# A change to a kernel

A Trainium2 kernel in raw Bass. Each change is traced through the code before it is run; then its result is given, and at the end why.

## The inputs

From the reference program:

~~~python
D_MODEL = 1024
BATCH = 1
SEQ = 1024
DEPTH = 2
GRID_W = 64
CTX_LEN = 256
N_EVEN = (DEPTH + 1) // 2
N_ODD = DEPTH // 2
D_FF = -(-(8 * D_MODEL) // (3 * 256)) * 256
NORM_EPS = 1e-6
D_HY = D_MODEL // 2
HY_ORDER = 2
HY_SHORT = 3
HY_EMB = 33
HY_BANDS = (HY_EMB - 1) // 2
HY_FILTER_ORDER = 64
HY_FAST_DECAY = 0.3
HY_SLOW_DECAY = 1.5
HY_TARGET = 1e-2
MLA_HEADS = 8
MLA_NOPE = 64
MLA_ROPE = 32
MLA_V = 64
MLA_Q_RANK = 384
MLA_KV_RANK = 256
MLA_SCALE = (MLA_NOPE + MLA_ROPE) ** -0.5
ROPE_AXIS = MLA_ROPE // 2
ROPE_BASE = 10000.0
Q_BLOCK = 128
EVEN_IN = (HY_ORDER + 1) * D_HY + MLA_Q_RANK + MLA_KV_RANK + MLA_ROPE
EVEN_MIX = D_HY + MLA_HEADS * MLA_V
D_RNN = 1280
RG_BLOCKS = 10
RG_BW = D_RNN // RG_BLOCKS
RG_CONV = 4
RG_C = 8.0
kernel_name = 'hybrid_hyena_mla_rglru_flow_block'
~~~

## The kernel

This version passes the check below. Parts that the changes do not touch are left out, as marked.

~~~python
import math
from contextlib import ExitStack, contextmanager
import numpy as np
import concourse.bass as bass
from concourse import mybir
F32 = mybir.dt.float32
F32R = mybir.dt.float32r
ACT = mybir.ActivationFunctionType
ALU = mybir.AluOpType
AX_X = mybir.AxisListType.X
P = 128
D = 1024
KT = D // P
LAT, CTX = 1024, 256
T = LAT + CTX
NT = T // P
# ... lines 17 to 21 left out
D_HY = 512
CT = D_HY // P
Q_RANK, KV_RANK, ROPE = 384, 256, 32
NOPE, VD, HEADS = 64, 64, 8
QD = NOPE + ROPE
LT = (Q_RANK + KV_RANK) // P
MLA_SCALE = QD ** -0.5
D_RNN = 1280
RT = D_RNN // P
HID_F = 64
EMB = 33
GRID_W = 64
# ... lines 34 to 46 left out
TAB = _n * P
# ... lines 48 to 50 left out
BASE = 16512
C0 = 0
SS0 = 2000
WS = KT * P
W0 = SS0 + T
S0 = W0 + 2 * WS
X0 = S0 + 4 * WS
H0 = X0 + KT * T
R0 = H0 + 2 * KT * T
END = (229368 - BASE) // 32 * 8
# ... lines 61 to 79 left out
    _p.w0, _p.a0, _p.last = _w, _a, _p is PHASES[-1]
# ... lines 81 to 84 left out
class Steps:
    def __init__(self, eng, sem):
        self.eng, self.sem, self.n, self.extra = eng, sem, 0, 0
    def __call__(self, ins, lag=0):
        self.n += 1
        ins.then_inc(self.sem, 1)
        if self.n > lag:
            self.eng.wait_ge(self.sem, self.extra + (self.n - lag))
    def settle(self):
        self.eng.wait_ge(self.sem, self.extra + self.n)
    @contextmanager
    def loop(self, count, per):
        before = self.n
        with self.eng.Fori(0, count) as i:
            self.extra = i * per
            yield i
        assert self.n == before + per, (self.n - before, per)
        self.extra, self.n = 0, before + count * per
class Kernel:
    def __init__(self, nc, ctx, dram):
        self.nc, self.ctx, self.d, self.placed = nc, ctx, dram, {}
        self.bank = ctx.enter_context(nc.psum_tensor("bank", [P, 8, BANK], F32))
# ... lines 107 to 115 left out
        self.ident, self.ones, self.mods, self.coef = c["ident"], c["ones"], c["mods"], c["coef"]
        self.gains, self.ada_b, self.cc, self.silu_c = c["gains"], c["ada_b"], c["cc"], c["silu_c"]
# ... lines 118 to 128 left out
        self.rstd_ready, self.bc_full, self.rr_ready = self.sem("rstd_ready"), self.sem("bc_full"), self.sem("rr_ready")
# ... lines 130 to 139 left out
        self.hy_gate = self.at("h_gate", H0, [P, CT, T])
        self.hy_spec = self.at("h_spec", H0 + 5120, [P, 14, D_HY])
        self.hy_tf = self.at("h_tf", H0 + 12288, [P, TAB])
        self.hy_landed, self.hy_spec_in, self.hy_gate_in = self.sem("y_landed"), self.sem("y_spec_in"), self.sem("y_gate_in")
        self.m_landed, self.m_folded = self.sem("m_landed"), self.sem("m_folded")
    def at(self, name, word, shape, dt=F32):
        key = (word, tuple(shape), str(dt))
        if key not in self.placed:
            self.placed[key] = self.nc.alloc_sbuf_tensor_at(name, shape, dt, offset=BASE + 4 * word)
        return self.placed[key]
    def sem(self, name):
        return self.ctx.enter_context(self.nc.semaphore(name))
# ... lines 152 to 158 left out
def load_weights(k, e, ph):
    with e.Fori(0, ph.pairs - 1 if ph.last else ph.pairs) as i:
        load_next(k, e, i + ph.w0)
def full(use):
    return use + 2
def split_hi(k, e, s, pair, sem, count):
    e.wait_ge(k.w_full[s], pair * 16 + 16)
    e.wait_ge(sem, count)
    e.activation(k.w_hi[s][:, :], k.w[s][:, :], ACT.Copy).then_inc(k.split_hi[s], 1)
# ... lines 168 to 171 left out
def product(k, e, s, out, kt, rhs, tokens, at=0, stride=P, first=True, last=True, ready=None, base=0):
    for kk in range(kt):
# ... lines 174 to 178 left out
        for n, (w, x) in enumerate(passes):
            for c, m in CHUNKS[tokens]:
                mm = e.matmul(out[:, c:c + m], w[:, c1:c1 + P], x[:, c:c + m],
                              start=(first and kk == 0 and n == 0), stop=(last and kk == kt - 1 and n == 2))
    return mm
FIRST_ORDER = [(kk, s) for kk in range(KT - 2) for s in range(2)] + [(kk, s) for s in range(2) for kk in (KT - 2, KT - 1)]
def first_pair(k, e, pair, use, rhs, tokens, ready, base):
# ... lines 186 to 188 left out
    for kk, s in FIRST_ORDER:
# ... lines 190 to 194 left out
        for n, (w, x) in enumerate(passes):
            for c, m in CHUNKS[tokens[s]]:
                mm = e.matmul(k.acc[s][:, c:c + m], w[:, c1:c1 + P], x[:, c:c + m],
                              start=(kk == 0 and n == 0), stop=(kk == KT - 1 and n == 2))
        if kk == KT - 1:
            mm.then_inc(k.acc_full[s], 1)
def item(k, e, s, pair, use, rhs, tokens, ready=None, base=0):
# ... lines 202 to 204 left out
NORM_TILES = [NT, NT, NT, LAT // P]
class Norm:
    def __init__(self, k, n):
# ... lines 208 to 214 stand in the diff
    def tensor(self, k, e):
        if k.sqs:
            e.wait_ge(k.ss_done, k.sqs)
        for j in range(self.tiles):
            mm = e.matmul(k.bank[:, 6, j:j + 1], k.ss[:, j * P:(j + 1) * P], k.ones[:, 0:1], start=True, stop=True)
        mm.then_inc(k.stat_full, 1)
        e.wait_ge(k.rstd_ready, self.n + 1)
        for c, (c0, n) in enumerate(self.chunks):
            if c == 2:
                e.wait_ge(k.rr_ready, self.bcs + 1)
            for j in range(c0 // P, (c0 + n) // P):
                at = j * P - c0
                mm = e.matmul(k.bank[:, 7 - c % 2, at:at + P], k.rstd[:, j:j + 1].to_broadcast([P, P]), k.ident[:, :],
# ... lines 228 to 238 stand in the diff
            e.tensor_tensor(k.h_lo[:, kk, 0:self.tokens], self.xr[:, kk % 2, 0:self.tokens],
                            k.h_hi[:, kk, 0:self.tokens].bitcast(F32), ALU.subtract).then_inc(k.h_ready, 1)
        for kk in range(KT):
            if kk >= 2:
                low(kk - 2)
                e.wait_ge(k.h_ready, self.h_base + kk - 1)
            e.tensor_tensor(self.xr[:, kk % 2, 0:self.tokens], k.x[:, kk, 0:self.tokens], self.rr[:, 0:self.tokens],
                            ALU.mult).then_inc(k.xr_ready, 1)
# ... lines 247 to 258 stand in the diff
                at = (n * 2 + who) * 2 * KT + kk
                half = self.xr[:, kk % 2, c0:c1]
                ins = e.activation(half, half, ACT.Identity, scale=k.coef_a(n, who, kk), bias=k.coef_b(n, who, kk))
            ins.then_inc(k.h_mid, 1)
# ... lines 263 to 329 stand in the diff
                scale = mods[:, 24 * n + 8:24 * n + 16, who]
                a = k.coef[:, (n * 2 + who) * 16:(n * 2 + who) * 16 + 8]
# ... lines 332 to 337 stand in the diff
    def sub(o, a, b, lag=0):
        steps(e.tensor_tensor(o, a, b, ALU.subtract), lag)
    def fma(o, a, c, b, op=ALU.add, lag=0):
        steps(e.scalar_tensor_tensor(out=o, in0=a, scalar=c, in1=b, op0=ALU.mult, op1=op), lag)
# ... lines 342 to 373 left out
    steps(e.scalar_tensor_tensor(out=y[:, 2], in0=x[:, 1], scalar=-0.5, in1=x[:, 0], op0=ALU.mult, op1=ALU.add))
# ... lines 375 to 377 left out
def forward(e, k, tab, xh, r, spread, re, im):
    c = TF[r]
    tile = [tab[:, (c + n) * P:(c + n + 1) * P] for n in range(2 if len(spread) == 1 else 3)]
# ... lines 381 to 388 left out
def inverse(e, tab, ys, r, pos, ct, out):
    c = TI[r]
    re, im = (ys[:, 2 * pos + n, ct * P:(ct + 1) * P] for n in range(2))
    if r in (0, 6):
        e.matmul(out, re, tab[:, (c + 1) * P:(c + 2) * P], start=True, stop=False)
        return e.matmul(out, im, tab[:, c * P:(c + 1) * P], start=False, stop=True)
    e.matmul(out, re, tab[:, (c + 1) * P:(c + 3) * P], start=True, stop=False)
    return e.matmul(out, im, tab[:, c * P:(c + 2) * P], start=False, stop=True)
def prologue(k):
    nc, d = k.nc, k.d
    Q = H0
    hw = k.at("hw", Q, [P, NT, D_HY])
    xh = k.at("f_xh", Q + 5120, [P, 12, D_HY])
    spec = k.at("f_spec", Q + 11264, [P, 14, D_HY])
    tab = k.at("f_tab", Q + 18432, [P, TAB])
    win = k.at("window", Q + 20864, [P, NT, D_HY])
# ... lines 405 to 422 stand in the diff
    MAGIC = 1.5 * 2.0 ** 23
    PI = float(np.nextafter(np.float32(math.pi), np.float32(0)))
    landed, w3_landed, mm_full, arg_ready = k.sem("f_landed"), k.sem("f_w3_landed"), k.sem("f_sums"), k.sem("f_arg")
    sin_ready, steps_sem, tile_full, hw_ready = k.sem("f_sin"), k.sem("f_steps"), k.sem("f_tile"), k.sem("f_hw")
    xh_ready, spec_full, spec_read, stored = k.sem("f_xh"), k.sem("f_spec"), k.sem("f_spec_read"), k.sem("f_stored")
    silu_ready, ident_landed, padded = k.sem("silu_ready"), k.sem("ident_landed"), k.sem("silu_padded")
    npos = {"lat": len(ORDER_LAT), "ctx": len(ORDER_CTX)}
    jobs = [("lat", 0), ("ctx", 0), ("lat", 1), ("ctx", 1)]
    before = [sum(npos[p] for p, _ in jobs[:j]) for j in range(5)]
    with nc.Block() as block:
        @block.sync
        def _(e):
            e.dma_start(zin[0:EMB, :], d["filter_z"]).then_inc(landed, 16)
            e.dma_start(w12[0:EMB, 0:HID_F], d["hy_w1"]).then_inc(landed, 16)
            e.dma_start(w12[0:HID_F, HID_F:2 * HID_F], d["hy_w2"]).then_inc(landed, 16)
            e.dma_start(k.mlp[0:HID_F, :], d["mlp"]).then_inc(landed, 16)
            e.dma_start(k.cc[:, :], d["cc"]).then_inc(vectors_landed, 16)
            e.dma_start(lam[:, :], d["rg_lam"]).then_inc(vectors_landed, 16)
            e.dma_start(k.c["pick"][:, :], d["pick"]).then_inc(vectors_landed, 16)
            e.dma_start(w3[0:HID_F, :], d["hy_w3"]).then_inc(w3_landed, 16)
# ... lines 443 to 452 stand in the diff
            e.wait_ge(others, 16 * len(names))
        @block.tensor
        def _(e):
            for s in range(2):
                e.sem_inc(k.acc_free[s], 1)
                e.sem_inc(k.acc_full[s], 1)
            e.wait_ge(landed, 64)
            for c, n in CHUNKS[T]:
                mm = e.matmul(k.acc[0][0:HID_F, c:c + n], w12[0:EMB, 0:HID_F], zin[0:EMB, c:c + n], start=True, stop=True)
            mm.then_inc(mm_full, 1)
# ... lines 463 to 465 left out
            for c, n in CHUNKS[T]:
                mm = e.matmul(k.acc[0][0:HID_F, c:c + n], w12[0:HID_F, HID_F:2 * HID_F], tmp[0:HID_F, c:c + n],
                              start=True, stop=True)
            mm.then_inc(mm_full, 1)
            e.wait_ge(sin_ready, 2)
            e.wait_ge(w3_landed, 16)
            for order in range(2):
                for t in range(NT):
# ... lines 474 to 482 stand in the diff
                    part = jobs[j][0]
                    e.wait_ge(xh_ready, j + 1)
                    residues, spread = (ORDER_LAT, SPREAD_LAT) if part == "lat" else (ORDER_CTX, SPREAD_CTX)
                    for pos, r in enumerate(residues):
                        g = before[j] + pos
                        if g >= 2:
# ... lines 489 to 497 stand in the diff
            e.wait_ge(acts, 2)
            setup(e.tensor_scalar(sp[:, 0:20], lam[:, :], -1.0, 0.0, ALU.mult, ALU.max))
            setup(e.tensor_scalar(sp[:, 40:60], sp[:, 20:40], 1.0, None, ALU.add))
# ... lines 501 to 504 left out
            steps = Steps(e, steps_sem)
            def reduce_angle(sums, n):
                rows = slice(0, HID_F)
                e.wait_ge(mm_full, n + 1)
                steps(e.tensor_scalar(arg[rows, :], sums[rows, 0:T], k.mlp[rows, n:n + 1], k.mlp[rows, 2:3], ALU.add, ALU.mult))
# ... lines 510 to 518 left out
            for order in range(2):
                for t in range(NT):
                    g = order * NT + t
                    e.wait_ge(tile_full, g + 1)
                    e.tensor_tensor(hw[:, t, :], k.bank[:, 6 + g % 2, :], win[:, t, :], ALU.mult).then_inc(hw_ready, 1)
                e.wait_ge(hw_ready, (order + 1) * NT)
                e.wait_ge(bias_landed, 16)
                for centre, n in ((M_LAT // 2, N_LAT), (M_LAT + M_CTX // 2, N_CTX)):
                    steps(e.scalar_tensor_tensor(out=hw[0:1, centre, :], in0=bias_row[0:1, order * D_HY:(order + 1) * D_HY],
                                                 scalar=1.0 / n, in1=hw[0:1, centre, :], op0=ALU.mult, op1=ALU.add), 1)
                steps.settle()
                j = 2 * order
                if not j:
                    e.wait_ge(k.ss_done, KT)
                if j:
                    e.wait_ge(spec_full, before[j])
                    e.wait_ge(stored, 16 * j)
                butterfly_lat(e, steps, hw[:, 0:M_LAT], xh, spec[:, 0:10])
                e.sem_inc(xh_ready, 1)
# ... lines 538 to 545 stand in the diff
            e.wait_ge(padded, 1)
            e.activation(k.silu_c[:, :].rearrange("p (k w) -> p k w", w=32)[:, :, 0:2],
                         k.cc[:, :].rearrange("p (k w) -> p k w", w=2), ACT.Silu).then_inc(silu_ready, 1)
# ... lines 549 to 553 left out
            for n in range(2):
                e.wait_ge(arg_ready, n + 1)
                e.activation(tmp[0:HID_F, :], arg[0:HID_F, :], ACT.Sin).then_inc(sin_ready, 1)
                e.wait_ge(x_landed, 16)
                for kk in range(n * KT // 2, (n + 1) * KT // 2):
                    if kk >= 2:
                        e.wait_ge(k.ss_done, kk - 1)
# ... lines 561 to 567 stand in the diff
                    g = before[j] + pos
# ... lines 569 to 585 stand in the diff
                e.wait_ge(k.sq_ready, kk + 1)
                e.tensor_tensor(k.ss[:, :], k.ss[:, :], sq[:, kk % 2, :], ALU.add).then_inc(k.ss_done, 1)
                e.wait_ge(k.ss_done, kk + 1)
    k.sqs += KT
def even_in(k):
    nc, d, ph = k.nc, k.d, PH["ev_in"]
    norm = Norm(k, 0)
    lat = k.at("lat", R0, [P, LT, T])
# ... lines 594 to 600 stand in the diff
    with nc.Block() as block:
        @block.sync
        def _(e):
# ... lines 604 to 610 stand in the diff
                    item(k, e, s, i + (w0 + 1), i + (a0 + 1), k.rhs_h, T)
        @block.scalar
# ... lines 613 to 619 stand in the diff
                e.activation(uc[:, s, :], k.acc[s][:, 0:T], ACT.Identity, scale=taps[:, i * 2 + s, 1:2],
                             bias=k.hy_b[:, bass.ds(i * 2 + s, 1)]).then_inc(centre, 1)
            with e.Fori(0, HP) as i:
                for s in range(2):
                    split_hi(k, e, s, i + (w0 + 1), k.acc_full[s], full(i + a0))
                    centres(i, s)
            for j in range(LT + 1):
                s, pair = j % 2, HP + j // 2
                if pair + 1 < ph.pairs:
                    split_hi(k, e, s, w0 + pair + 1, k.acc_full[s], full(a0 + pair))
                e.wait_ge(k.acc_full[s], full(a0 + pair))
                if j < LT:
                    e.activation(lat[:, j, :], k.acc[s][:, 0:T], ACT.Copy).then_inc(k.acc_free[s], 1)
                else:
# ... lines 634 to 643 stand in the diff
                    e.wait_ge(centre, i * 2 + (s + 1))
                    n = 0
                    for a, b in ((0, LAT), (LAT, T)):
# ... lines 647 to 655 left out
                    e.wait_ge(k.acc_free[s], i + (a0 + 2))
                    e.sem_inc(done, 1)
            for pair in range(HP + 1, ph.pairs):
# ... lines 659 to 664 stand in the diff
            e.wait_ge(k.xr_ready, norm.h_base + KT)
            latent_inputs(k, e)
            with e.Fori(0, HP) as i:
                for s in range(2):
                    e.wait_ge(done, i * 2 + (s + 1))
                    e.dma_start(d["u"][i * 2 + s], uc[:, s, :]).then_inc(stored, 16)
                    e.wait_ge(stored, i * 32 + (16 * s + 16))
                    e.sem_inc(uc_free, 1)
# ... lines 673 to 681 left out
    for kk in range(3):
        e.tensor_scalar(k.wq[:, kk, :], k.wq[:, kk, :], k.g_lat[:, kk:kk + 1], None, ALU.mult).then_inc(k.m_folded, 1)
    for kk in range(2):
        e.tensor_scalar(k.wkv[:, kk, :], k.wkv[:, kk, :], k.g_lat[:, 3 + kk:4 + kk], None, ALU.mult).then_inc(k.m_folded, 1)
def latents(k):
    nc, d = k.nc, k.d
    lat = k.at("lat", R0, [P, LT, T])
    rope = k.at("rope", R0 + 6400, [P, T])
    kT = k.at("kT", H0, [P, HEADS, T])
    qT = k.at("qT", H0 + 10240, [P, HEADS, T])
    v = k.at("v", X0, [P, NT, HEADS * VD])
    wq, wkv, gq, gk, cos = k.wq, k.wkv, k.gq, k.gk, k.cos
    sin = k.at("sin", R0 + 7680, [P, NT, ROPE])
    sqc = k.at("sqc", S0, [P, 2, LT, P])
    at = R0 + 8000
    assert at + 4488 <= END
# ... lines 698 to 706 left out
    t1 = k.at("rot1", S0 + 1280, [P, HEADS, ROPE])
    t2 = k.at("rot2", S0 + 1536, [P, HEADS, ROPE])
    sin_landed, sq_ready = k.sem("m_sin"), k.sem("m_sq")
    sums, trq_full, trk_full = k.sem("m_sums"), k.sem("m_trq"), k.sem("m_trk")
    ms, sd, hsq, hss, hsd, vout, tok = (k.sem("m_" + n) for n in ("ms", "sd", "hsq", "hss", "hsd", "v", "tok"))
    q_out, k_out = k.sem("m_q_out"), k.sem("m_k_out")
    steps_sem = k.sem("m_steps")
# ... lines 714 to 717 left out
    turned = lambda s, half: k.bank[0:QD, 4 * s + 2 * half:4 * s + 2 * half + 2, :].rearrange("p b (h c) -> p b h c", c=P)
    tokens = lambda a, t: a[0:QD, :, t * P:(t + 1) * P].rearrange("p (b h) c -> p b h c", b=2)
    with nc.Block() as block:
# ... lines 721 to 725 left out
        def _(e):
            def products(t):
                s, cols = t % 2, slice(t * P, (t + 1) * P)
                if t >= 2:
                    e.wait_ge(q_out, t - 1)
                for half in range(2):
                    for kk in range(3):
                        e.matmul(k.bank[:, 4 * s + half, 0:HH * QD], lat[:, kk, cols],
                                 wq[:, kk, half * HH * QD:(half + 1) * HH * QD], start=(kk == 0), stop=(kk == 2))
                if t >= 2:
                    e.wait_ge(k_out, t - 1)
                for half in range(2):
                    for kk in range(2):
                        e.matmul(k.bank[:, 4 * s + 2 + half, :], lat[:, 3 + kk, cols],
                                 wkv[:, kk, half * 512:(half + 1) * 512], start=(kk == 0), stop=(kk == 1))
                e.transpose(k.bank[:, 4 * s + 1, 384:384 + ROPE], rope[0:ROPE, cols], k.ident[0:ROPE, 0:ROPE])
                e.wait_ge(sq_ready, t + 1)
                for kk in range(LT):
                    c = 384 if kk < 3 else 386
                    mm = e.matmul(k.bank[:, 4 * s, c:c + 1], sqc[:, s, kk, :], k.ones[:, 0:1],
                                  start=kk in (0, 3), stop=kk in (2, 4))
                mm.then_inc(sums, 1)
            def turn(t):
                s = t % 2
                e.wait_ge(tok, t + 1)
                e.wait_ge(vout, t + 1)
                for h in range(HEADS):
                    mm = e.transpose(k.bank[0:QD, 4 * s + h // 4, (h % 4) * P:(h % 4 + 1) * P], qb[:, s, h, :], k.ident[:, :])
                mm.then_inc(trq_full, 1)
                for h in range(HEADS):
                    mm = e.transpose(k.bank[0:QD, 4 * s + 2 + h // 4, (h % 4) * P:(h % 4 + 1) * P], kb[:, s, h, :],
                                     k.ident[:, :])
                mm.then_inc(trk_full, 1)
# ... lines 759 to 765 left out
        def _(e):
            def square(t):
                if t >= 2:
                    e.wait_ge(sums, t - 1)
                e.activation(sqc[:, t % 2, :, :], lat[:, :, t * P:(t + 1) * P], ACT.Square).then_inc(sq_ready, 1)
            def queries_out(t):
                e.wait_ge(trq_full, t + 1)
                e.activation(tokens(qT, t), turned(t % 2, 0), ACT.Copy).then_inc(q_out, 1)
            square(0)
            square(1)
            for t in range(NT):
# ... lines 777 to 785 left out
                e.activation(v[:, t, :].rearrange("p (b h c) -> p b h c", b=2, c=VD), kvps(s)[:, :, :, NOPE:],
                             ACT.Copy, scale=st[:, 5:6]).then_inc(vout, 1)
# ... lines 788 to 793 left out
        def _(e):
            steps = Steps(e, steps_sem)
            def keys_out(t):
                e.wait_ge(trk_full, t + 1)
                e.tensor_copy(tokens(kT, t), turned(t % 2, 1)).then_inc(k_out, 1)
            for t in range(NT):
                s = t % 2
                q, kk_, kr = qb[:, s, :, :], kb[:, s, :, :], k.bank[:, 4 * s + 1, 384:384 + ROPE]
                e.wait_ge(sums, t + 1)
# ... lines 803 to 832 left out
                for x, out, tmp1, tmp2, n in ((q[:, :, NOPE:QD], q[:, :, NOPE:QD], t1[:, :, :], t2[:, :, :], HEADS),
# ... lines 834 to 836 left out
                    for a in range(2):
                        pick = lambda y, b: y.rearrange("p h (g c) -> p h g c", g=2)[:, :, :, 8 * b:8 * b + 8]
# ... lines 839 to 842 left out
                e.tensor_copy(kk_[:, :, NOPE:QD], kout[:, :, :].to_broadcast([P, HEADS, ROPE])).then_inc(tok, 1)
            keys_out(NT - 1)
def attention(k):
# ... lines 846 to 857 left out
    DEPTH = 7
# ... lines 859 to 901 left out
    with nc.Block() as block:
        @block.sync
        def _(e):
            e.wait_ge(hi_ready, 2 * HEADS)
            e.wait_ge(lo_ready, 2 * HEADS)
            e.dma_start(k.hy_tf[:, :], d["tab_f"]).then_inc(k.hy_landed, 16)
# ... lines 908 to 936 left out
        def _(e):
            def scores(h, j):
                e.wait_ge(hi_ready, 2 * h + 2)
                if h or j >= 8:
                    e.wait_ge(mx_done, h * NT + j)
# ... lines 942 to 944 left out
                for c, m in CHUNKS[T] if j < 8 else [(LAT, CTX)]:
                    out = c if j < 8 else 0
                    mm = e.matmul(score_sums(h, j)[:, out:out + m], q, k_hi[h % 2][0:QD, c:c + m], start=True, stop=True)
                mm.then_inc(s_full, 1)
# ... lines 949 to 952 left out
            def spread(h, p):
                e.wait_ge(mx_done, h * NT + 2 * p + 2 if h or p == 4 else 8)
                out = free_slot(row_slot[h, p])
                for n in range(2):
                    j = 2 * p + n
                    mm = e.matmul(out[:, n * P:(n + 1) * P], mx[:, h % 2, j:j + 1].to_broadcast([P, P]), ident_r[:, :],
                                  start=True, stop=True)
                mm.then_inc(slot_full, 1)
            def transposed(u):
# ... lines 962 to 968 left out
                for i, (a, b) in enumerate(passes):
                    mm = e.matmul(out[:, 0:m], a[n][0:QD + 1, kt * P:(kt + 1) * P], b[n][0:QD + 1, q0:q0 + m],
                                  start=(i == 0), stop=(i == 2))
                mm.then_inc(slot_full, 1)
            def values(h, kt):
                if kt == 0 and h >= 2:
                    e.wait_ge(att_done, 2 * (h - 1))
                for c in range(2):
                    u = h * UNITS + 2 * kt + c
                    e.wait_ge(slot_read, unit_slot[u] + 1)
                    mm = e.matmul(k.bank[64 * c:64 * c + 64, 6 + h % 2, :], v[:, kt, h * VD:(h + 1) * VD], pT[:, u % DEPTH, :],
                                  start=(kt == 0), stop=(kt == NT - 1))
                mm.then_inc(pv_done, 1)
            def context(h):
# ... lines 983 to 985 left out
                for n in range(2):
                    probs = pT[:, (u + n) % DEPTH, 0:CTX]
                    e.matmul(out[0:64, 0:CTX], v[:, 8 + n, h * VD:(h + 1) * VD], probs, start=(n == 0), stop=(n == 1))
                    mm = e.matmul(out[64:128, 0:CTX], k.ones[:, 0:64], probs, start=(n == 0), stop=(n == 1))
                mm.then_inc(slot_full, 1)
            def row_sums(h):
                e.wait_ge(sum_done, (h + 1) * ADDS)
                out = free_slot(sum_slot[h])
                for c in range(2):
                    mm = e.matmul(out[64 * c:64 * c + 64, :], k.ones[:, 0:64], acc[:, h % 2, c, :], start=True, stop=True)
                mm.then_inc(slot_full, 1)
# ... lines 997 to 1022 left out
        def _(e):
            def maximum(h, j):
                e.wait_ge(s_full, h * NT + j + 1)
# ... lines 1026 to 1034 left out
            def invert(h, c):
                e.wait_ge(slot_read, sum_slot[h] + 1)
                part = rs[:, c * CTX:(c + 1) * CTX]
                e.reciprocal(part, part).then_inc(ri_ready, 1)
            def scale(h, c):
                e.wait_ge(ri_ready, 2 * h + 2)
                e.wait_ge(pv_done, (h + 1) * NT)
# ... lines 1042 to 1095 left out
        def _(e):
            def row(h, p):
# ... lines 1098 to 1101 left out
            def exps(u):
# ... lines 1103 to 1105 left out
                if old >= 0 and old % UNITS < 20:
                    e.wait_ge(pv_done, old // UNITS * NT + old % UNITS // 2 + 1)
# ... lines 1108 to 1112 left out
            def context(h):
# ... lines 1114 to 1117 left out
                e.activation(ctx_raw[:, :], k.bank[:, slot_bank(slot), 0:CTX], ACT.Copy).then_inc(slot_read, 1)
            def row_sums(h):
# ... lines 1120 to 1123 left out
                e.activation(rs[:, :], k.bank[:, slot_bank(slot), :], ACT.Copy).then_inc(slot_read, 1)
            row96 = lambda a: a[96:97, :].rearrange("p (b n) -> p b n", n=P)
            ones = k.ones[96:97, :].unsqueeze(1).to_broadcast([1, NT, P])
            for n in range(2):
                e.activation(row96(k_hi[n]), ones, ACT.Copy).then_inc(edges, 1)
                e.activation(row96(k_lo[n]), ones, ACT.Copy, scale=0.0).then_inc(edges, 1)
                e.activation(row96(q_lo[n]), ones, ACT.Copy, scale=0.0).then_inc(edges, 1)
            slots(row, exps, row_sums, row, context)
def hyena(k):
    nc, d = k.nc, k.d
    CH = D_HY // 2
# ... lines 1135 to 1149 left out
    yr_full, yr_read, z_ready, steps_sem = (k.sem("y_" + n) for n in ("yrf", "yrr", "z", "steps"))
# ... lines 1151 to 1162 left out
    sums = lambda h: k.bank[:, 4 * h:4 * h + 3, :].rearrange("p b n -> p (b n)")
    with nc.Block() as block:
        @block.sync
        def _(e):
            e.dma_start(ti[:, :], d["tab_i"]).then_inc(ti_landed, 16)
            for j, (part, order) in enumerate(JOBS):
                if j:
                    e.wait_ge(sp_read, pb[2 * j])
                    e.dma_start(spec[:, 0:2 * len(resid[part]), :], d["spec_" + part][order]).then_inc(spec_in, 16)
# ... lines 1172 to 1177 left out
        def _(e):
            e.wait_ge(landed, 32)
            for pair in pairs:
                for j, part, order, h in pair:
# ... lines 1182 to 1184 left out
                    for m in range(blocks[part]):
                        for c in range(2):
                            tok = tok0[part] + m * P
                            tr = e.transpose(k.bank[:, 4 * h + m // 2, m % 2 * CH + c * P:m % 2 * CH + (c + 1) * P],
                                             z[:, 2 * h + c, tok:tok + P], k.ident[:, :])
                        if m % 2:
                            tr.then_inc(zt_full, 1)
                for j, part, order, h in pair:
                    e.wait_ge(xh_ready, j + 1)
                    for pos, r in enumerate(resid[part]):
                        b = 4 * h + pos % 4
                        if pos >= 4:
                            e.wait_ge(sp_read, pb[j] + pos - 3)
                        forward(e, k, tf, xh[h], r, spread[part][r], k.bank[:, b, 0:CH], k.bank[:, b, CH:]
                                ).then_inc(sp_full, 1)
                for j, part, order, h in pair:
# ... lines 1201 to 1203 left out
                    for c in range(2):
# ... lines 1205 to 1207 left out
                        for pos, r in enumerate(resid[part]):
                            o = yo[part][r]
                            mm = inverse(e, ti, ys[h], r, pos, c, out[:, o:o + (P if r in (0, 6) else 2 * P)])
                        mm.then_inc(yr_full, 1)
        @block.scalar
        def _(e):
            for pair in pairs:
                for j, part, order, h in pair:
                    for m in range(0, blocks[part], 2):
                        e.wait_ge(zt_full, (zb[j] + m) // 2 + 1)
                        e.activation(zt[h][:, m:m + 2, :].rearrange("p m c -> p (m c)"), k.bank[:, 4 * h + m // 2, :],
                                     ACT.Copy).then_inc(zt_read, 1)
                for j, part, order, h in pair:
                    for c in range(2):
                        e.wait_ge(yr_full, 2 * j + c + 1)
                        e.activation(yr[h][:, c, 0:width[part]], sums(h)[:, 0:width[part]], ACT.Copy).then_inc(yr_read, 1)
        @block.vector
        def _(e):
            steps = Steps(e, steps_sem)
# ... lines 1227 to 1230 left out
            def products(j, part, h):
                for pos in range(len(resid[part])):
                    g = pb[j] + pos
                    e.wait_ge(sp_full, g + 1)
                    b = 4 * h + pos % 4
                    z2 = k.bank[:, b, :].rearrange("p (n c) -> p n c", n=2)
                    hr, hi = (spec[:, 2 * pos + n, h * CH:(h + 1) * CH] for n in range(2))
                    t = terms[g % 2]
                    if g >= 2:
                        e.wait_ge(ys_done, g - 1)
                    real = t.rearrange("p a n c -> p (a n) c")[:, 0:4:3, :]
                    steps(e.tensor_tensor(real, z2, hr.unsqueeze(1).to_broadcast([P, 2, CH]), ALU.mult), 1)
                    steps(e.scalar_tensor_tensor(out=t[:, 1, 0, :], in0=z2[:, 1, :], scalar=-1.0, in1=hi, op0=ALU.mult,
                                                 op1=ALU.mult), 1)
                    e.tensor_tensor(t[:, 0, 1, :], z2[:, 0, :], hi, ALU.mult).then_inc(sp_read, 1)
                    steps.settle()
                e.wait_ge(sp_read, pb[j] + pos + 1)
# ... lines 1248 to 1397 left out
def ffn(k, layer):
    nc, d, ph = k.nc, k.d, PH[f"ffn{layer}"]
    w0, a0, last = ph.w0, ph.a0, ph.last
    base = k.sqs
    tokens = T if layer == 0 else LAT
    norm = Norm(k, 2 * layer + 1)
# ... lines 1404 to 1410 left out
    cleared, stored = k.sem(f"ffn_cleared{layer}"), k.sem(f"ffn_stored{layer}")
    rows = gate_rows(k, layer, 5)
    half = KT // 2
# ... lines 1414 to 1524 left out
    norm = Norm(k, 2)
# ... lines 1526 to 1531 left out
    centre, conv, gw_in, steps_sem = k.sem("r_centre"), k.sem("r_conv"), k.sem("r_gw"), k.sem("r_steps")
    decay, root, v_ready, y_done, gelu_done = (k.sem("r_" + n) for n in ("decay", "root", "v", "y", "gelu"))
# ... lines 1534 to 1536 left out
    bias = k.rg_ba[:, :].rearrange("p (n g) -> p n g", g=4)
# ... lines 1538 to 1674 left out
    half = RT // 2
# ... lines 1676 to 1753 left out
        kk = np.arange(length, dtype=np.float32)
# ... lines 1755 to 1758 left out
        half = length // 2
# ... lines 1760 to 1765 left out
    row = np.repeat(np.arange(LAT // GRID_W, dtype=np.float32), GRID_W)
# ... lines 1767 to 1769 left out
    for g, pos in enumerate((row, col)):
# ... lines 1771 to 1777 left out
    kk, mm = w.shape
# ... lines 1779 to 1830 left out
    o["pick"] = np.ascontiguousarray(np.tile(np.eye(32, 2, dtype=np.float32), (4, 1)))
# ... lines 1832 to 1851 left out
~~~

## The check

Each version is built for the chip and then run in the instruction-level simulator with its race detector on. The run must end, and the outputs must be finite and agree with the reference within bounds. A version can fail by a data race, a semaphore race, a deadlock, NaN or inf, wrong values, a read of memory that it has not written, or a refusal by the build. The simulator fills memory that was never written with NaN and refuses most reads of bytes that still belong to an earlier tile. The race detector takes semaphore waits and drains, with what follows from them, as order. Queue order serves between TensorE's matmuls and transposes, except in the row-tile case below; on another engine it does not order a compute instruction's write after an earlier compute instruction's read, whatever the distance. It also counts as data races, when nothing orders them, two engines on one PSUM bank and 32-partition quadrant, reads included; two matmuls from different row tiles of one tiling mode into one bank and quadrant; and two Pool instructions in which different Q7 cores both read or both write the same 16 partitions, the cores being counted from each operand's start partition. A wait on an engine's compute instruction covers its earlier compute instructions. Most reads of SBUF or PSUM bytes last written under another tensor's name are refused, padding included.

## Change 1, to the kernel above

~~~diff
--- before.py
+++ after.py
@@ -208,7 +208,7 @@
         self.n, self.tiles = n, NORM_TILES[n]
         self.tokens = self.tiles * P
         self.chunks = CHUNKS[self.tokens]
-        self.rr = k.at(f"rr{n}", R0 + T, [P, T])
+        self.rr = k.at(f"rr{n}", R0 + T if n else R0 + 5504, [P, T])
         self.xr = k.at(f"xr{n}", R0 + 2 * T, [P, 2, T])
         self.bcs = sum(len(CHUNKS[t * P]) for t in NORM_TILES[:n])
         self.h_base = n * KT
@@ -228,11 +228,15 @@
                               start=True, stop=True)
             mm.then_inc(k.bc_full, 1)
     def vector(self, k, e):
+        self.invert(k, e)
+        self.apply(k, e)
+    def invert(self, k, e):
         t = self.tiles
         e.wait_ge(k.stat_full, self.n + 1)
         e.tensor_scalar(k.stat[:, 0:t], k.bank[:, 6, 0:t], 1.0 / D, EPS, ALU.mult, ALU.add).then_inc(k.ms_ready, 1)
         e.wait_ge(k.sd_ready, self.n + 1)
         e.reciprocal(k.rstd[:, 0:t], k.stat[:, 0:t]).then_inc(k.rstd_ready, 1)
+    def apply(self, k, e):
         e.wait_ge(k.rr_ready, self.bcs + len(self.chunks))
         def low(kk):
             e.wait_ge(k.hi_ready, self.h_base + kk + 1)
@@ -247,12 +251,17 @@
         low(KT - 2)
         low(KT - 1)
     def scalar(self, k, e):
+        self.root(k, e)
+        self.modulate(k, e)
+    def root(self, k, e):
         t, n = self.tiles, self.n
         e.wait_ge(k.ms_ready, n + 1)
         e.activation(k.stat[:, 0:t], k.stat[:, 0:t], ACT.Sqrt).then_inc(k.sd_ready, 1)
         for c, (c0, m) in enumerate(self.chunks):
             e.wait_ge(k.bc_full, self.bcs + c + 1)
             e.activation(self.rr[:, c0:c0 + m], k.bank[:, 7 - c % 2, 0:m], ACT.Copy).then_inc(k.rr_ready, 1)
+    def modulate(self, k, e):
+        n = self.n
         for kk in range(KT):
             e.wait_ge(k.xr_ready, self.h_base + kk + 1)
             for who, (c0, c1) in enumerate(((0, LAT), (LAT, T))[:1 + (self.tokens > LAT)]):
@@ -263,67 +272,71 @@
             e.wait_ge(k.h_mid, self.h_base + kk + 1)
             e.activation(k.h_hi[:, kk, 0:self.tokens], self.xr[:, kk % 2, 0:self.tokens], ACT.Copy
                          ).then_inc(k.hi_ready, 1)
-ADA_M = 3
+ADA_M = 2
 ADA_LOADS = 2 * 48 // ADA_M
+ADA_BUFS = 4
+ADA_FIRST = 2 * KT // ADA_M
 class Stream:
     def __init__(self, k):
         words = KT * ADA_M * P
-        assert H0 + 30080 + ADA_M * P <= END - words and words <= 4 * WS
-        self.w = [k.at(f"ada_w{s}", at, [P, KT, ADA_M * P]) for s, at in enumerate((S0, END - words))]
-        self.full = [k.sem(f"ada_landed{s}") for s in range(2)]
-        self.sums = [k.sem(f"ada_sums{s}") for s in range(2)]
-        self.read = [k.sem(f"ada_read{s}") for s in range(2)]
-        self.stored = [k.sem(f"ada_stored{s}") for s in range(2)]
-        self.columns = [k.sem(f"ada_columns{s}") for s in range(2)]
+        places = (S0, S0 + words, END - 2 * words, END - words)
+        assert 2 * words <= 4 * WS and H0 + 29056 <= END - 2 * words
+        self.w = [k.at(f"ada_w{n}", at, [P, KT, ADA_M * P]) for n, at in enumerate(places)]
+        self.full = [k.sem(f"ada_landed{n}") for n in range(ADA_BUFS)]
+        self.sums, self.read, self.stored, self.columns = (k.sem(f"ada_{n}") for n in ("sums", "read", "stored", "columns"))
         self.row = [k.at(f"ada_row{s}", H0 + 28544 + s * ADA_M * P, [P, ADA_M * P]) for s in range(2)]
         self.group = [[k.bank[32 * j:32 * j + 32, 4 + s, 0:ADA_M * P] for j in range(4)] for s in range(2)]
         self.out = [k.bank[:, 4 + s, 0:ADA_M * P] for s in range(2)]
         self.turned = [k.bank[:, 4 + s, ADA_M * P:ADA_M * (P + 2)] for s in range(2)]
         self.made = self.copied = 0
     def load(self, k, e):
-        for s in range(2):
-            e.dma_start(self.w[s][:, :, :], k.d["ada_w"][s]).then_inc(self.full[s], 16)
-        with e.Fori(0, ADA_LOADS // 2 - 1) as i:
-            for s in range(2):
-                e.wait_ge(self.sums[s], i + 1)
-                e.dma_start(self.w[s][:, :, :], k.d["ada_w"][i * 2 + (s + 2)]).then_inc(self.full[s], 16)
+        for n in range(ADA_LOADS):
+            if n >= ADA_BUFS:
+                e.wait_ge(self.sums, n - ADA_BUFS + 1)
+            e.dma_start(self.w[n % ADA_BUFS][:, :, :], k.d["ada_w"][n]).then_inc(self.full[n % ADA_BUFS], 16)
+    def turn(self, k, e, n):
+        s = n % 2
+        e.wait_ge(self.read, n + 1)
+        for m in range(ADA_M):
+            tr = e.matmul(self.turned[s][:, 2 * m:2 * m + 2], self.row[s][:, m * P:(m + 1) * P],
+                          k.c["pick"][:, :], start=True, stop=True)
+        tr.then_inc(self.columns, 1)
     def products(self, k, e, count):
-        with e.Fori(0, count) as n:
-            i = n + self.made
-            for s in range(2):
-                e.wait_ge(self.full[s], i * 16 + 16)
-                e.wait_ge(self.stored[s], i + 1)
-                for half in range(2):
-                    for j in range(4):
-                        kk = 4 * half + j
-                        mm = e.matmul(self.group[s][j], k.silu_c[:, 32 * kk:32 * kk + 32], self.w[s][:, kk, :],
-                                      start=(half == 0), stop=(half == 1))
-                mm.then_inc(self.sums[s], 1)
-            for s in range(2):
-                e.wait_ge(self.read[s], i + 1)
-                for m in range(ADA_M):
-                    tr = e.matmul(self.turned[s][:, 2 * m:2 * m + 2], self.row[s][:, m * P:(m + 1) * P],
-                                  k.c["pick"][:, :], start=True, stop=True)
-                tr.then_inc(self.columns[s], 1)
+        for n in range(self.made, self.made + count):
+            s, w = n % 2, self.w[n % ADA_BUFS]
+            e.wait_ge(self.full[n % ADA_BUFS], 16 * (n // ADA_BUFS) + 16)
+            if n >= 2:
+                e.wait_ge(self.stored, n - 1)
+            for half in range(2):
+                for j in range(4):
+                    kk = 4 * half + j
+                    mm = e.matmul(self.group[s][j], k.silu_c[:, 32 * kk:32 * kk + 32], w[:, kk, :],
+                                  start=(half == 0), stop=(half == 1))
+            mm.then_inc(self.sums, 1)
+            if n:
+                self.turn(k, e, n - 1)
         self.made += count
+    def store(self, k, e, n):
+        s = n % 2
+        e.wait_ge(self.columns, n + 1)
+        e.activation(k.mods[:, 2 * ADA_M * n:2 * ADA_M * (n + 1)], self.turned[s], ACT.Copy).then_inc(self.stored, 1)
     def copy(self, k, e, count):
-        with e.Fori(0, count) as n:
-            i = n + self.copied
-            for s in range(2):
-                e.wait_ge(self.sums[s], i + 1)
-                e.activation(self.row[s][:, :], self.out[s], ACT.Copy).then_inc(self.read[s], 1)
-            for s in range(2):
-                e.wait_ge(self.columns[s], i + 1)
-                e.activation(k.mods[:, bass.ds(i * (4 * ADA_M) + 2 * ADA_M * s, 2 * ADA_M)], self.turned[s], ACT.Copy
-                             ).then_inc(self.stored[s], 1)
+        for n in range(self.copied, self.copied + count):
+            s = n % 2
+            e.wait_ge(self.sums, n + 1)
+            if n >= 2:
+                e.wait_ge(self.columns, n - 1)
+            e.activation(self.row[s][:, :], self.out[s], ACT.Copy).then_inc(self.read, 1)
+            if n:
+                self.store(k, e, n - 1)
         self.copied += count
-    def coefficients(self, k, e, steps):
-        for s in range(2):
-            e.wait_ge(self.stored[s], ADA_LOADS // 2 + 1)
+    def coefficients(self, k, e, steps, norms):
+        first, last = 24 * norms[0], 24 * norms[-1] + (16 if len(norms) == 1 else 24)
         mods = k.mods[:, :].rearrange("p (m w) -> p m w", w=2)
-        bias = k.ada_b[:, :].unsqueeze(2).to_broadcast([P, 96, 2])
-        steps(e.tensor_tensor(mods, mods, bias, ALU.add))
-        for n in range(4):
+        part = mods[:, first:last, :]
+        bias = k.ada_b[:, first:last].unsqueeze(2).to_broadcast([P, last - first, 2])
+        steps(e.tensor_tensor(part, part, bias, ALU.add))
+        for n in norms:
             gain = k.gains[:, n * KT:(n + 1) * KT]
             for who in range(2):
                 shift = mods[:, 24 * n:24 * n + 8, who]
@@ -332,6 +345,10 @@
                 b = k.coef[:, (n * 2 + who) * 16 + 8:(n * 2 + who) * 16 + 16]
                 steps(e.scalar_tensor_tensor(out=a, in0=scale, scalar=1.0, in1=gain, op0=ALU.add, op1=ALU.mult))
                 steps(e.tensor_copy(b, shift))
+    def gate_bias(self, k, e, steps):
+        mods = k.mods[:, :].rearrange("p (m w) -> p m w", w=2)[:, 16:24, :]
+        bias = k.ada_b[:, 16:24].unsqueeze(2).to_broadcast([P, 8, 2])
+        steps(e.tensor_tensor(mods, mods, bias, ALU.add))
 def butterfly_lat(e, steps, x, y, t):
     def add(o, a, b, lag=0):
         steps(e.tensor_tensor(o, a, b, ALU.add), lag)
@@ -405,18 +422,20 @@
     arg = k.at("f_arg", Q + 25984, [P, T])
     tmp = k.at("f_tmp", Q + 27264, [P, T])
     zin = k.at("f_z", Q + 28544, [P, T])
-    w3 = k.at("f_w3", S0 + KT * ADA_M * P, [P, 2 * D_HY])
+    w3 = k.at("f_w3", W0 + 2 * D_HY, [P, 2 * D_HY])
     sq = k.at("sq_first", Q + 5120, [P, 2, T])
-    ada = Stream(k)
+    ada = k.ada = Stream(k)
+    norm = Norm(k, 0)
     names = ["gains", "ada_b", "hy_w", "hy_b", "g_lat", "rg_w", "rg_b", "rg_ba", "ones"]
     lam, sp = k.rg_lam, k.rg_sp
     x_landed, vectors_landed, others, win_landed, tab_landed = (k.sem(n) for n in (
         "x_landed", "vectors_landed", "constants_landed", "window_landed", "table_landed"))
     decay_steps, acts, cleared = k.sem("decay_steps"), k.sem("setup_acts"), k.sem("x_cleared")
-    w12 = k.at("f_w12", Q + 29824, [P, 2 * HID_F])
+    w12 = k.at("f_w12", SS0, [P, 2 * HID_F])
     bias_row = k.at("f_bias_row", W0, [P, 2 * D_HY])
     bias_landed = k.sem("filter_bias_landed")
     TWO_PI = 2.0 * math.pi
+    ADA_AT = (12, 12)
     C1 = 6.28125
     C2 = float(np.float32(TWO_PI - C1))
     C3 = float(np.float32(TWO_PI - C1 - C2))
@@ -443,10 +462,11 @@
             e.dma_start(bias_row[0:1, :], d["hy_bias"]).then_inc(bias_landed, 16)
             e.dma_start(k.ident[:, :], d["ident"]).then_inc(ident_landed, 16)
             e.dma_start(win[:, :, :], d["window"]).then_inc(win_landed, 16)
+            e.dma_start(tab[:, :], d["tab_f"]).then_inc(tab_landed, 16)
             e.dma_start(k.x[:, :, :], d["x"]).then_inc(x_landed, 16)
-            e.dma_start(tab[:, :], d["tab_f"]).then_inc(tab_landed, 16)
             for name in names:
                 e.dma_start(k.c[name][:, :], d[name]).then_inc(others, 16)
+            e.wait_ge(mm_full, 1)
             ada.load(k, e)
             e.wait_ge(xh_ready, 3)
             load_pair(k, e, 0)
@@ -474,9 +494,11 @@
                     g = order * NT + t
                     if g >= 2:
                         e.wait_ge(hw_ready, g - 1)
+                    if g == NT:
+                        e.wait_ge(k.rr_ready, len(norm.chunks))
                     e.matmul(k.bank[:, 6 + g % 2, :], tmp[0:HID_F, t * P:(t + 1) * P],
                              w3[0:HID_F, order * D_HY:(order + 1) * D_HY], start=True, stop=True).then_inc(tile_full, 1)
-                ada.products(k, e, 4)
+                ada.products(k, e, ADA_AT[order])
                 if order == 0:
                     e.wait_ge(tab_landed, 16)
                 for j in (2 * order, 2 * order + 1):
@@ -489,9 +511,13 @@
                             e.wait_ge(spec_read, g - 1)
                         b = 2 * (g % 2)
                         forward(e, k, tab, xh, r, spread[r], k.bank[:, b, :], k.bank[:, b + 1, :]).then_inc(spec_full, 1)
-                        if part == "lat" and pos in (2, 4):
+                        if part == "lat" and pos >= 2:
                             ada.products(k, e, 1)
-            ada.products(k, e, ADA_LOADS // 2 - ada.made)
+                if order == 0:
+                    e.wait_ge(hw_ready, NT)
+                    norm.tensor(k, e)
+            ada.products(k, e, ADA_LOADS - ada.made)
+            ada.turn(k, e, ADA_LOADS - 1)
         @block.vector
         def _(e):
             setup = Steps(e, decay_steps)
@@ -538,8 +564,11 @@
                 e.wait_ge(spec_full, before[j + 1])
                 butterfly_ctx(e, steps, hw[:, M_LAT:NT], xh)
                 e.sem_inc(xh_ready, 1)
-            e.wait_ge(others, 16 * len(names))
-            ada.coefficients(k, e, steps)
+                if order == 0:
+                    norm.invert(k, e)
+                    e.wait_ge(others, 16 * len(names))
+                    e.wait_ge(ada.stored, ADA_FIRST)
+                    ada.coefficients(k, e, steps, [0])
         @block.scalar
         def _(e):
             e.wait_ge(vectors_landed, 48)
@@ -561,7 +590,7 @@
                     e.activation(sq[:, kk % 2, :], k.x[:, kk, :], ACT.Square).then_inc(k.sq_ready, 1)
             for j, (part, order) in enumerate(jobs):
                 if part == "lat":
-                    ada.copy(k, e, 4)
+                    ada.copy(k, e, ADA_AT[order])
                 if j:
                     e.wait_ge(stored, 16 * j)
                 for pos in range(npos[part]):
@@ -569,17 +598,19 @@
                     e.wait_ge(spec_full, g + 1)
                     b = 2 * (g % 2)
                     e.activation(spec[:, 2 * pos:2 * pos + 2, :], k.bank[:, b:b + 2, :], ACT.Copy).then_inc(spec_read, 1)
-                    if part == "lat" and pos in (2, 4):
+                    if part == "lat" and pos >= 2:
                         ada.copy(k, e, 1)
                 e.wait_ge(spec_read, before[j + 1])
                 e.dma_start(d["spec_" + part][order], spec[:, 0:2 * npos[part], :]).then_inc(stored, 16)
-            ada.copy(k, e, ADA_LOADS // 2 - ada.copied)
+                if j == 1:
+                    norm.root(k, e)
+            ada.copy(k, e, ADA_LOADS - ada.copied)
+            ada.store(k, e, ADA_LOADS - 1)
             e.wait_ge(stored, 64)
         @block.gpsimd
         def _(e):
             e.memset(k.silu_c[:, :], 0.0).then_inc(padded, 1)
-            for s in range(2):
-                e.sem_inc(ada.stored[s], 1)
+            e.wait_ge(mm_full, 2)
             e.memset(k.ss[:, :], 0.0).then_inc(cleared, 1)
             e.wait_ge(cleared, 1)
             for kk in range(KT):
@@ -594,7 +625,7 @@
     rope = k.at("rope", R0 + 6400, [P, T])
     uc = k.at("uc", R0 + 7680, [P, 2, T])
     centre, done, steps_sem, stored = k.sem("tap1"), k.sem("conv3_done"), k.sem("conv3_steps"), k.sem("u_stored")
-    uc_free = k.sem("uc_free")
+    uc_free, coef_sem = k.sem("uc_free"), k.sem("coef_steps")
     w0, a0 = ph.w0, ph.a0
     HP = 6
     taps = k.hy_w[:, :].rearrange("p (m t) -> p m t", t=3)
@@ -604,7 +635,6 @@
             load_weights(k, e, ph)
         @block.tensor
         def _(e):
-            norm.tensor(k, e)
             first_pair(k, e, w0, a0, k.rhs_h, (T, T), k.h_ready, norm.h_base)
             with e.Fori(0, ph.pairs - 1) as i:
                 for s in range(2):
@@ -613,7 +643,7 @@
         def _(e):
             for s in range(2):
                 split_hi(k, e, s, w0, k.acc_full[s], 1)
-            norm.scalar(k, e)
+            norm.modulate(k, e)
             def centres(i, s):
                 e.wait_ge(k.acc_full[s], full(i + a0))
                 e.wait_ge(uc_free, i * 2 + (s + 1))
@@ -634,10 +664,10 @@
                     e.activation(rope[0:ROPE, :], k.acc[s][0:ROPE, 0:T], ACT.Copy).then_inc(k.acc_free[s], 1)
         @block.vector
         def _(e):
-            steps = Steps(e, steps_sem)
+            steps, coef_steps = Steps(e, steps_sem), Steps(e, coef_sem)
             for s in range(2):
                 split_lo(k, e, s, w0)
-            norm.vector(k, e)
+            norm.apply(k, e)
             with steps.loop(HP, 6) as i:
                 for s in range(2):
                     split_lo(k, e, s, i + (w0 + 1))
@@ -659,6 +689,8 @@
                 for s in range(2):
                     split_lo(k, e, s, w0 + pair)
             fold_gains(k, e)
+            k.ada.gate_bias(k, e, coef_steps)
+            k.ada.coefficients(k, e, coef_steps, [1, 2, 3])
         @block.gpsimd
         def _(e):
             e.sem_inc(uc_free, 2)
~~~

### Trace

1. Hunks in order.
- `rr0` moves to R0+5504.
- `vector` splits into `invert` and `apply`; `scalar` splits into `root` and `modulate`.
- `ADA_M` becomes 2, with 48 loads, four weight buffers, single `sums/read/stored/columns` semaphores, and banks 4 and 5.
- `coefficients` takes a list of norms; `gate_bias` is new.
- `w3` goes to W0+1024, `w12` to SS0, and `k.ada` and a prologue `Norm(k, 0)` appear.
- The `tab` DMA moves ahead of `x`; sync waits `mm_full` 1 before `ada.load`.
- Tensor gets `ADA_AT` counts, a `rr_ready` wait at g == NT, `norm.tensor` after order 0, and a final `turn`.
- Vector gets `norm.invert` and coefficients [0]; scalar gets `norm.root` at j == 1 and a final `store`.
- Pool waits `mm_full` 2 and loses the `stored` increments.
- `even_in` keeps `modulate` and `apply`, drops `norm.tensor`, and adds `gate_bias` and coefficients [1, 2, 3].

2. Addresses in words: S0 = 5328, X0 = 9424, H0 = 19664, R0 = 40144, END = 212856 // 32 * 8 = 53208. A stream buffer is 8*2*128 = 2048 words. The places are 5328, 7376, 49112 and 51160. Both asserts hold: 4096 <= 4096, and H0+29056 = 48720 <= 49112. The last buffer ends exactly at 53208. Space closes.

3. What lies under the new buffers? `zin` covers 48208 to 49488, so it overlaps both rows (48208 to 48720) and buffer 2. The only shown reader of `zin` is the first filter matmul group, which gives `mm_full` 1, and `e.wait_ge(mm_full, 1)` precedes `ada.load`. The rows are written after `sums`, and TensorE raises that later than the filter matmuls. Both overlaps are ordered.

4. `w12` at 2000 lies under `k.ss`. Its last reader is the second filter group, `mm_full` 2, and Pool waits for 2 before its memset. `w3` occupies 4304 to 5328, the second weight slot. `load_pair` follows `xh_ready` 3. Vector gives that after `hw_ready` 20, which needs `tile_full` 20, so every `w3` read is done. Ordered.

5. `rr0` starts at H0+25984 and is 1280 words long, which is exactly `arg`. ScalarE reads `arg` in the Sin and later writes `rr0`; queue order alone would not cover that write after read. The chain is Sin gives `sin_ready` 2, tensor waits for it, its later broadcasts give `bc_full`, and `root` waits for `bc_full`. That closes it. In `even_in`, `lat` and `rope` cover `rr0`, but they are written after `acc_full` values that need all of `h_ready`, hence all `xr` multiplies.

6. Stream pipeline by hand.
- n = 0: tensor waits `full[0]` 16, multiplies into bank 4, `sums` 1. Scalar copies row 0, `read` 1.
- n = 1: bank 5, `sums` 2, then `turn(0)` waits `read` 1 and gives `columns` 1. Scalar copies row 1, then `store(0)` waits `columns` 1 and gives `stored` 1.
- n = 2: tensor waits `stored` 1 and reuses bank 4; scalar waits `columns` 1 before overwriting row 0.
- n = 20: `full[0]` reaches 16*5+16 = 96 and `stored` 19 is store(18), the previous user of bank 4.
- n = 47: `sums` 48, `turn(46)`, then the final `turn(47)` and `store(47)` give 48 each.

The load of n = 4 waits `sums` 1, which frees buffer 0. Columns 256 to 260 fit the bank.

7. Do the counts match? The 10 planes of `spec[:, 0:10]` are five positions, so each lat job gives three products (pos 2, 3, 4) on both engines. Totals are 12+3 = 15, 12+3 = 30, then 18, making 48. `mods` takes 4 columns per load, 192 in all. Norm 0 needs rows 0 to 16, which is 8 loads, and `ADA_FIRST` is 8. Bias is added to 0:16, 16:24 and 24:96 once each. The host packing of `ada_w` is left out.

8. Could the new prologue norm deadlock? Tensor needs `hw_ready` 10 and then `rstd_ready` 1. Vector reaches `invert` after `butterfly_ctx` of order 0, needing `stat_full`, which tensor gives first. Scalar reaches `root` after the spectra of job 1, all already produced. Vector's later wait for `stored` 8 is met by the first 12 copies. No cycle. Banks 6 and 7 are free after `hw_ready` 10, and g == NT waits `rr_ready` 3, so reuse is ordered too.

9. Is `k.ss` complete at the moved read? `if k.sqs:` runs before the block's later `k.sqs += KT`, so no direct wait may be emitted. However, vector executes `e.wait_ge(k.ss_done, KT)` before its first `xh_ready` increment, and tensor waits `xh_ready` 1 before reaching the norm. Ordered transitively.

10. The other operand of that matmul is `k.ones[:, 0:1]`. "ones" stands in `names`, and its writer is the sync DMA `e.dma_start(k.c[name][:, :], d[name]).then_inc(others, 16)`. Which wait gives tensor that DMA's completion? The printed waits on `others` are sync's, after `load_pair`, and vector's `e.wait_ge(others, 16 * len(names))`, which comes after `norm.invert`. `invert` itself waits for `stat_full`, the result of the very matmul reading `k.ones`. So vector's wait is too late.

11. Does some other edge reach it? Tensor's printed waits before the norm are on `landed`, `sin_ready`, `w3_landed`, `tab_landed`, `hw_ready`, `xh_ready`, `spec_read`, `ada.full`, `ada.read` and `ada.stored`. The scalar and Pool waits behind these name `vectors_landed`, `x_landed`, `padded` and spectra. Sync issues the `ada_w` DMAs after the constants, so `ada.full` implies issue of `ones`, not landing. The Trainium skill's DMA page states that completion is not FIFO per issuing engine and that only the full count shows all data landed. Lines 463 to 465, 501 to 504 and 549 to 553 are left out. The old tensor code had no prologue read of `ones`, and the later vector wait would be superfluous had vector waited earlier.

12. The same question for `k.ident` in the broadcast: it has its own `ident_landed`, whose wait is not printed, so nothing is concluded there.

13. `even_in` reads of `mods` and `coef` cross the block boundary. Coefficients 1 to 3 write other columns than `modulate` reads. No fault seen.

14. Weighing. Addresses, the stream and the norm handshakes hold together. The moved `norm.tensor` reads `k.ones` while its DMA write is ordered with tensor by no printed wait. In time the DMA probably lands long before, so values would be right, but the race detector goes by waits. The forecast is a data race on `ones`. The doubt lies in the left-out lines and in how DMAs of one queue are treated.

Verdict before the run: it fails with a data race (chance of passing: 30 in 100).

### Result

The version passed the check. It also gave the right result on a Trainium2 chip.

## Why change 1 passed

A near version failed with a data race:

~~~text
PsumBankConflict: PSUM bank conflict (core 0): Activation READ(bank) and the earlier PE WRITE(bank) both use PSUM bank 6, partitions 0-31, and nothing orders them: the earlier instruction is PE instruction #235 and engine Activation is only synchronized with PE instructions through #232.
Prior Instruction I-543 :  PE Matmult wait:S[f_hw]>=9 out=[dt.float32@bank_set+3072:[[4096, 128], [1, 512]]] in=[dt.float32@w_raw1_50_set+512:[[1024, 64], [1, 512]], dt.float32@f_tmp_94_set:[[1280, 64], [1, 128]]] start_tensor_calc=True stop_tensor_calc=True tile_size=(64, 128) tile_position=(0, 0)  update:S[f_tile]++1
[cut]
~~~

From that version to this one:

~~~diff
--- before.py
+++ after.py
@@ -495,4 +495,6 @@
                     if g >= 2:
                         e.wait_ge(hw_ready, g - 1)
+                    if g == NT:
+                        e.wait_ge(k.rr_ready, len(norm.chunks))
                     e.matmul(k.bank[:, 6 + g % 2, :], tmp[0:HID_F, t * P:(t + 1) * P],
                              w3[0:HID_F, order * D_HY:(order + 1) * D_HY], start=True, stop=True).then_inc(tile_full, 1)
~~~

The tightest place is PSUM bank 6, shared by the filter tiles and the norm now run in the prologue. In `root`, ScalarE copies the three broadcast chunks from `k.bank[:, 7 - c % 2, 0:m]`: banks 7, 6, 7. TensorE then goes on, and its first tile of order 1 (g = 10) writes `k.bank[:, 6 + g % 2, :]`, bank 6. Its `hw_ready` wait for 9 covers only VectorE's read of tile 8. Nothing in it speaks of ScalarE.

The line that closes this is `e.wait_ge(k.rr_ready, len(norm.chunks))` at `g == NT`, a wait for 3. By queue order it also covers bank 7 for g = 11.

The near version lacks only that line. Its message fits: the PE write waits `S[f_hw]>=9`, goes to `bank_set+3072` (6*512, bank 6) and reads `w3` at +512, hence order 1, g = 10. The message does not name the Activation read's line; likely it is the chunk c = 1 copy. The deciding rule, from the message and the PSUM page, is that two engines may not use one bank and quadrant unordered.

The trace in hindsight. Step 11 went wrong. It says `ada.full` "implies issue of `ones`, not landing", from the DMA page's "completion is not FIFO". That page's example is a later DMA on one engine. It also says that each semaphore increment is strongly ordered behind every earlier write of its SDMA engine. The first `ada_w` load fills 128 partitions, so it likely uses all 16 engines. It is issued after `ones`, and TensorE waits for its full 16 in `products` before `norm.tensor`. By the page that covers `ones`, and `ident` too, which step 12 left open. The DRAM-side shape is not printed, and no output shows which edge the race detector used; an unseen wait is possible.

Step 14 inherits the error. The passing version has no reported race on `ones`. Step 8 closed the bank 6 reuse correctly with `rr_ready` 3, though without naming ScalarE's read as the danger. The addresses in steps 2 to 5 and the pipeline counts in step 6 recount correctly. Step 7 takes the number of lat positions from `spec[:, 0:10]`, but that slice is only the last argument of `butterfly_lat`. `spec` has 14 planes and a job stores two per position, so a lat job likely has seven positions and five products, giving 17, then 34, then 14 left; `ORDER_LAT` is not printed. The total of 48 and the match between the engines hold either way, since both use the same condition and the same remainder. The rest of step 7 recounts correctly.

To carry over. When a norm's broadcasts are moved between other users of the same PSUM banks, check that the next writer of each bank waits for the last reader on every engine. Before calling a constant's DMA unordered, check whether the reader waits for the full count of a later DMA of the same issuing engine that uses all 16 engines.
